# A change to a kernel

A Trainium2 kernel in Tile. Each change is traced through the code before it is run; then its result is given, and at the end why.

## The inputs

From the reference program:

~~~python
D_MODEL = 1024
BATCH = 1
SEQ = 128
DEPTH = 2
DEC_BATCH = 1
DEC_SEQ = 512
PAST_LEN = 128
GRID_W = 64
RET_HEADS = 8
RET_DK = 64
RET_DV = 64
RET_QK = RET_HEADS * RET_DK
RET_WIDTH = RET_HEADS * RET_DV
RET_CHUNK = 128
RET_DECAY_OFFSET = 5.0
MLA_HEADS = 8
MLA_NOPE = 64
MLA_ROPE = 32
MLA_V = 64
MLA_WIDTH = MLA_HEADS * MLA_V
Q_RANK = 256
KV_RANK = 128
D_MIX = RET_WIDTH + MLA_WIDTH
IN_COLS = 2 * RET_QK + 2 * RET_WIDTH + Q_RANK + KV_RANK + MLA_ROPE
D_FF = ((8 * D_MODEL // 3 + 255) // 256) * 256
N_MOD = 6
ROPE_BASE = 10000.0
ATTN_BLOCK = 128
EPS = 1e-6
kernel_name = 'hybrid_retention_mla_diffusion_step'
_drawn_inputs = setup_inputs
def setup_inputs(seed: int = 0) -> dict:
    key = jax.random.key(seed)
    keys = jax.random.split(key, 32)
    def nrm(i, shape, scale):
        return jax.random.normal(keys[i], shape, jnp.float32) * scale
    def gain(i, shape):
        return 1.0 + 0.05 * jax.random.normal(keys[i], shape, jnp.float32)
    decay_base = RET_DECAY_OFFSET + jnp.arange(RET_HEADS, dtype=jnp.float32)
    st_shape = (DEC_BATCH, DEPTH, RET_HEADS, RET_DK, RET_DV)
    return {
        'x_prompt': nrm(0, (BATCH, SEQ, D_MODEL), 1.0),
        'x_sample': nrm(1, (DEC_BATCH, DEC_SEQ, D_MODEL), 1.0),
        'cache_ckv': nrm(2, (DEC_BATCH, DEPTH, PAST_LEN, KV_RANK), 1.0),
        'cache_krope': nrm(3, (DEC_BATCH, DEPTH, PAST_LEN, MLA_ROPE), 1.0),
        'state_ret_fwd': nrm(4, st_shape, 0.5),
        'state_ret_bwd': nrm(5, st_shape, 0.5),
        'c': nrm(6, (DEC_BATCH, D_MODEL), 1.0),
        'c_ctx': nrm(7, (D_MODEL,), 1.0),
        'w_mod': nrm(8, (DEPTH, D_MODEL, N_MOD * D_MODEL), 0.5 * D_MODEL ** -0.5),
        'b_mod': nrm(9, (DEPTH, N_MOD * D_MODEL), 0.02),
        'g_norm_mix': gain(10, (DEPTH, D_MODEL)),
        'g_norm_ffn': gain(11, (DEPTH, D_MODEL)),
        'w_in': nrm(12, (DEPTH, D_MODEL, IN_COLS), D_MODEL ** -0.5),
        'g_q_a': gain(13, (DEPTH, Q_RANK)),
        'w_q_b': nrm(14, (DEPTH, Q_RANK, MLA_HEADS * (MLA_NOPE + MLA_ROPE)), Q_RANK ** -0.5),
        'g_kv_a': gain(15, (DEPTH, KV_RANK)),
        'w_kv_b': nrm(16, (DEPTH, KV_RANK, MLA_HEADS * (MLA_NOPE + MLA_V)), KV_RANK ** -0.5),
        'g_qn': gain(17, (DEPTH, MLA_NOPE)),
        'g_qr': gain(18, (DEPTH, MLA_ROPE)),
        'g_kn': gain(19, (DEPTH, MLA_NOPE)),
        'g_kr': gain(20, (DEPTH, MLA_ROPE)),
        'ret_p_fwd': decay_base + nrm(21, (DEPTH, RET_HEADS), 0.1),
        'ret_p_bwd': decay_base + nrm(22, (DEPTH, RET_HEADS), 0.1),
        'g_ret_gn': gain(23, (DEPTH, RET_WIDTH)),
        'b_ret_gn': nrm(24, (DEPTH, RET_WIDTH), 0.02),
        'w_o': nrm(25, (DEPTH, D_MIX, D_MODEL), D_MIX ** -0.5),
        'w_ffn_in': nrm(26, (DEPTH, D_MODEL, 2 * D_FF), D_MODEL ** -0.5),
        'w_ffn_out': nrm(27, (DEPTH, D_FF, D_MODEL), D_FF ** -0.5),
    }
def setup_inputs(seed=0):
    import zlib
    import numpy as np
    out = dict(_drawn_inputs(seed))
    spreads = {}
    factors = {'cache_ckv': 6.494,
     'cache_krope': 8.0,
     'state_ret_fwd': 3.18,
     'state_ret_bwd': 3.065,
     'g_norm_ffn': 2.885,
     'g_q_a': 8.0,
     'g_qn': 8.0,
     'g_qr': 8.0,
     'g_kn': 8.0,
     'g_ret_gn': 6.182,
     'b_ret_gn': 8.0}
    for name, (base, spread) in spreads.items():
        noise = np.random.default_rng([zlib.crc32(name.encode()), seed]).standard_normal(out[name].shape)
        drawn = base * np.exp(spread * noise) if base else spread * noise
        out[name] = __import__('jax').numpy.asarray(drawn.astype(out[name].dtype))
    for name, factor in factors.items():
        out[name] = (out[name] * factor).astype(out[name].dtype)
    return out
~~~

## The kernel

This version passes the check below. Parts that the changes do not touch are left out, as marked.

~~~python
from contextlib import ExitStack
import concourse.bass as bass
import concourse.tile as tile
from concourse import mybir
from concourse._compat import with_exitstack
F32 = mybir.dt.float32
F32R = mybir.dt.float32r
I32 = mybir.dt.int32
U32 = mybir.dt.uint32
AF = mybir.ActivationFunctionType
ALU = mybir.AluOpType
AX = mybir.AxisListType
P = 128
D = 1024
NL = 2
H = 8
NT = 5
TT = NT * P
KD = D // P
DFF = 2816
NFF = DFF // P
CHUNKS = ((0, 8), (8, 16), (16, 22))
EPS = 1e-6
NGC = 29
C_MIX, C_FFN, C_QA, C_KVA, C_RG, C_RB, C_QN, C_KN = 0, 8, 16, 18, 19, 23, 27, 28
def ffn_out_units(c0, c1):
    return list(range(c0, c1, 2))
def weight_units():
    u = []
    for k in range(2):
        u.append(("in_low", (0, k), 1024))
    for k in range(2):
        u.append(("in_low", (1, k), 640))
    for r in range(4):
        u.append(("in_rg", r, 1024))
    for r in range(4):
        for k in range(4):
            u.append(("in_ret", (r, k), 768))
    for p in range(4):
        u.append(("kvq", p, 640))
    for q in range(4):
        for k in range(2):
            u.append(("w_o", (q, k), 1024))
    for c0, c1 in CHUNKS:
        for f in range(c0, c1):
            for g in range(2):
                u.append(("ffn_in", (f, g), 1024))
        for half in range(2):
            for k in ffn_out_units(c0, c1):
                u.append(("ffn_out", (half, k), 1024))
    return u
@with_exitstack
def tile_hybrid_step(
    ctx: ExitStack,
    tc: tile.TileContext,
    x_prompt, x_sample, ckvT_c, krope_c, states, cond, w_mod, b_mod, gcols, g_kva_row, g_qr_row,
    g_kr_row, retp, wts, ident_d, jblk_d, ropeq_d, ident8_d, rope32_d, dpos_d, qexp_d, kexp_d,
    y_prompt, y_sample, o_ckv, o_krope, o_sf, o_sb,
):
    nc = tc.nc
    V, S, PE = nc.vector, nc.scalar, nc.tensor
    cp = ctx.enter_context(tc.tile_pool(name="const", bufs=1))
    sl = ctx.enter_context(tc.tile_pool(name="slots", bufs=19))
    s4 = ctx.enter_context(tc.tile_pool(name="slots4", bufs=20))
    rp = ctx.enter_context(tc.tile_pool(name="raw", bufs=3))
    wp = ctx.enter_context(tc.tile_pool(name="wgt", bufs=4))
    mp = ctx.enter_context(tc.tile_pool(name="small", bufs=24))
    lp = ctx.enter_context(tc.tile_pool(name="layer", bufs=1))
    p1 = ctx.enter_context(tc.tile_pool(name="p1", bufs=4, space=bass.MemoryType.PSUM))
    p2 = ctx.enter_context(tc.tile_pool(name="p2", bufs=2, space=bass.MemoryType.PSUM))
    dp = ctx.enter_context(tc.tile_pool(name="dram", bufs=1, space=bass.MemoryType.DRAM))
    cnt = [0]
    def nm(s):
        cnt[0] += 1
        return f"{s}_{cnt[0]}"
    def big(shape, s, dt=F32):
        t = sl.tile([P, 1280], dt, tag="sl", name=nm(s))
        return view(t, shape)
    def slot(shape, s, dt=F32):
        t = s4.tile([P, 512], dt, tag="s4", name=nm(s))
        return view(t, shape)
    def view(t, shape):
        n = 1
        for d in shape[1:]:
            n *= d
        t = t[:, :n]
        if len(shape) == 3:
            return t.rearrange("p (a b) -> p a b", b=shape[2])
        if len(shape) == 4:
            return t.rearrange("p (a b c) -> p a b c", b=shape[2], c=shape[3])
        if len(shape) == 5:
            return t.rearrange("p (a b c d) -> p a b c d", b=shape[2], c=shape[3], d=shape[4])
        return t
    def small(w, s):
        return mp.tile([P, 32], F32, tag="sm", name=nm(s))[:, :w]
    def ps1(s):
        return p1.tile([P, 512], F32, tag="b1", name=nm(s))
    def ps2(s):
        return p2.tile([P, 1024], F32, tag="b2", name=nm(s))
    def f(ap):
        return ap.bitcast(F32)
    nc.scalar.preload_act_table_set("natural_log_exp_and_others")
    def const(shape, src, name, eng=None):
        t = cp.tile(shape, F32, name=name)
        (eng or nc.sync).dma_start(out=t, in_=src)
        return t
    ident = const([P, P], ident_d, "ident")
    cond_t = const([P, KD, 2], cond, "cond_t")
    b_mod_flat = b_mod
    sc_e = cp.tile([P, KD, 2], F32, name="sc_e")
    S.activation(out=sc_e, in_=cond_t, func=AF.Exp, scale=-1.0)
    V.tensor_scalar(out=sc_e, in0=sc_e, scalar1=1.0, scalar2=None, op0=ALU.add)
    V.reciprocal(out=sc_e, in_=sc_e)
    V.tensor_tensor(out=sc_e, in0=sc_e, in1=cond_t, op=ALU.mult)
    scv = cp.tile([P, KD, 2, 16], F32, name="scv")
    V.tensor_copy(out=scv, in_=sc_e.unsqueeze(3).broadcast_to([P, KD, 2, 16]))
    eps_t = cp.tile([P, 1], F32, name="eps_t")
    V.memset(eps_t, EPS)
    modT = [cp.tile([P, 48, 2], F32, name=f"modT{l}") for l in range(NL)]
    gt_d = [[dp.tile([2, D], F32, name=f"gt_d{l}_{i}") for i in range(2)] for l in range(NL)]
    def gemv_steps(l, g, first=False):
        acc = ps1("gemv")
        for k in range(KD):
            raws = []
            for i in range(2):
                if first:
                    raw = big([P, 1024], "wm")
                else:
                    raw = rp.tile([P, 1024], F32, tag="raw", name=nm("wm"))
                c = g * 2048 + i * 1024
                nc.sync.dma_start(out=raw, in_=w_mod[l, k * P:(k + 1) * P, c:c + 1024])
                raws.append(raw)
            for j in range(4):
                PE.matmul(acc[32 * j:32 * j + 32, :], lhsT=scv[:, k].rearrange("p a b -> p (a b)"),
                          rhs=raws[j // 2][:, 512 * (j % 2):512 * (j % 2) + 512], start=(k == 0), stop=(k == KD - 1),
                          tile_position=(0, 32 * j))
            yield 1.0
        bm = slot([P, 512], "bm")
        for j in range(4):
            nc.sync.dma_start(out=bm[32 * j:32 * j + 32, :],
                              in_=b_mod_flat[l, g, j].unsqueeze(0).broadcast_to([32, 512]))
        rows = slot([P, 512], "rows")
        V.tensor_tensor(out=rows, in0=acc, in1=bm, op=ALU.add)
        tr = ps1("gemvT")
        for c in range(4):
            PE.transpose(tr[:, c * P:(c + 1) * P], rows[:, c * P:(c + 1) * P], ident)
        src = tr.rearrange("p (c j s r) -> p j c s r", c=4, j=4, s=2, r=16)
        dst = modT[l][:, 16 * g:16 * g + 16, :].rearrange("p (j c) s -> p j c s", j=4)
        for j in range(4):
            V.tensor_copy(out=dst[:, j], in_=src[:, j, :, :, 0])
        if g > 0:
            gi, j0 = (0, 0) if g == 1 else (1, 2)
            for j in range(2):
                for s in range(2):
                    r = 32 * (j0 + j) + 16 * s
                    nc.sync.dma_start(out=gt_d[l][gi][s:s + 1, 512 * j:512 * j + 512], in_=rows[r:r + 1, :])
        yield 0.5
    def run(gen):
        for _ in gen:
            pass
    units = []
    for l in range(NL):
        off = 0
        for kind, args, w in weight_units():
            units.append((l, kind, args, off, w))
            off += P * w
    state = {"next": 0}
    ready = []
    def prefetch(n):
        while len(ready) < n and state["next"] < len(units):
            l, kind, args, off, w = units[state["next"]]
            state["next"] += 1
            raw = rp.tile([P, 1024], F32, tag="raw", name=nm("raw"))[:, :w]
            nc.sync.dma_start(out=raw, in_=wts[l, off:off + P * w].rearrange("(p f) -> p f", p=P))
            hi = wp.tile([P, 1024], F32R, tag="wh", name=nm("wh"))[:, :w]
            lo = wp.tile([P, 1024], F32R, tag="wl", name=nm("wl"))[:, :w]
            S.copy(out=hi, in_=raw)
            V.tensor_tensor(out=lo, in0=raw, in1=f(hi), op=ALU.subtract)
            ready.append((kind, args, hi, lo))
    LOOK = 2
    RATIO = 1.2
    def take(n, kind):
        prefetch(n)
        got = [ready.pop(0) for _ in range(n)]
        for g in got:
            assert g[0] == kind, (g[0], kind)
        return [(g[2], g[3]) for g in got]
    def mm3(ps, a, b, first, last):
        (ah, al), (bh, bl) = a, b
        PE.matmul(ps, lhsT=ah, rhs=bh, start=first, stop=False)
        PE.matmul(ps, lhsT=ah, rhs=bl, start=False, stop=False)
        PE.matmul(ps, lhsT=al, rhs=bh, start=False, stop=last)
    def rsqrt_of(v, w):
        y = small(w, "ry")
        a = small(w, "ra")
        V.tensor_scalar(out=y.bitcast(I32), in0=v.bitcast(I32), scalar1=-0.5, scalar2=1597463007.0,
                        op0=ALU.mult, op1=ALU.add)
        if w == 1:
            V.tensor_scalar(out=v, in0=v, scalar1=-0.5, scalar2=None, op0=ALU.mult)
            for _ in range(3):
                V.tensor_scalar(out=a, in0=y, scalar1=y, scalar2=v, op0=ALU.mult, op1=ALU.mult)
                V.scalar_tensor_tensor(out=y, in0=a, scalar=1.5, in1=y, op0=ALU.add, op1=ALU.mult)
            return y
        for _ in range(3):
            V.scalar_tensor_tensor(out=a, in0=y, scalar=-0.5, in1=y, op0=ALU.mult, op1=ALU.mult)
            V.tensor_tensor(out=a, in0=a, in1=v, op=ALU.mult)
            V.scalar_tensor_tensor(out=y, in0=a, scalar=1.5, in1=y, op0=ALU.add, op1=ALU.mult)
        return y
    gc_t = const([P, NL, NGC], gcols, "gc_t")
    xs_next = [[slot([P, 512], "x") for _ in range(2)] for _ in range(NT)]
    def load_x0(ts):
        for t in ts:
            for h in range(2):
                c = slice(h * 512, (h + 1) * 512)
                nc.sync.dma_start(out=xs_next[t][h], in_=x_prompt[:, c] if t == 4 else x_sample[t * P:(t + 1) * P, c])
    load_x0((0,))
    run(gemv_steps(0, 0, first=True))
    prefetch(3)
    load_x0((1, 2, 3, 4))
    jblk = const([P, P], jblk_d, "jblk")
    ropeq = const([P, 2, 4, 64], ropeq_d, "ropeq")
    ident8 = const([P, P], ident8_d, "ident8")
    rope32 = const([P, 2, 4, 32], rope32_d, "rope32")
    dpos = const([P, 2, P], dpos_d, "dpos")
    qexp = const([P, 2, P], qexp_d, "qexp")
    kexp = const([P, 2], kexp_d, "kexp")
    gkva = const([P, NL, P], g_kva_row.unsqueeze(0).broadcast_to([P, NL, P]), "gkva")
    gqr = const([P, NL, 32], g_qr_row.unsqueeze(0).broadcast_to([P, NL, 32]), "gqr")
    gkr = const([P, NL, 32], g_kr_row.unsqueeze(0).broadcast_to([P, NL, 32]), "gkr")
    pr = const([P, 32], retp.unsqueeze(0).broadcast_to([P, 32]), "pr")
    LG = cp.tile([P, 32], F32, name="LG")
    LGP = cp.tile([P, NL, 2, 4], F32, name="LGP")
    G128 = cp.tile([P, NL, 2, 4], F32, name="G128")
    LG4 = LG.rearrange("p (l d h) -> p l d h", l=NL, d=2)
    def log_gammas():
        lgbuf = slot([P, 12, 32], "lgbuf")
        lgi = [0]
        def tiny(n):
            lgi[0] += 1
            return lgbuf[:, lgi[0] - 1]
        n_t, f_t, e_t, w_t = tiny("lg_n"), tiny("lg_f"), tiny("lg_e"), tiny("lg_w")
        magic = 12582912.0
        pc = tiny("lg_pc")
        V.tensor_scalar(out=pc, in0=pr, scalar1=-100.0, scalar2=120.0, op0=ALU.max, op1=ALU.min)
        V.tensor_scalar(out=n_t, in0=pc, scalar1=magic, scalar2=None, op0=ALU.add)
        V.tensor_scalar(out=n_t, in0=n_t, scalar1=magic, scalar2=None, op0=ALU.subtract)
        V.tensor_tensor(out=f_t, in0=n_t, in1=pc, op=ALU.subtract)
        ln2 = 0.6931471805599453
        S.activation(out=w_t, in_=n_t, func=AF.Exp, scale=-ln2)
        V.tensor_scalar(out=w_t, in0=w_t, scalar1=1.0 + 2.0 ** -8, scalar2=None, op0=ALU.mult)
        V.tensor_scalar(out=w_t.bitcast(U32), in0=w_t.bitcast(U32), scalar1=0x7F800000, scalar2=None,
                        op0=ALU.bitwise_and)
        coef = [1.0]
        for i in range(1, 9):
            coef.append(coef[-1] * ln2 / i)
        V.tensor_scalar(out=e_t, in0=f_t, scalar1=coef[8], scalar2=None, op0=ALU.mult)
        for i in range(7, 0, -1):
            V.scalar_tensor_tensor(out=e_t, in0=e_t, scalar=coef[i], in1=f_t, op0=ALU.add, op1=ALU.mult)
        V.scalar_tensor_tensor(out=e_t, in0=e_t, scalar=1.0, in1=w_t, op0=ALU.add, op1=ALU.mult)
        om, es, s_t, s2 = tiny("lg_om"), tiny("lg_es"), tiny("lg_s"), tiny("lg_s2")
        V.tensor_scalar(out=om, in0=e_t, scalar1=-1.0, scalar2=1.0, op0=ALU.mult, op1=ALU.add)
        S.activation(out=LG, in_=om, func=AF.Ln)
        V.tensor_scalar(out=es, in0=e_t, scalar1=0.5, scalar2=None, op0=ALU.min)
        V.tensor_scalar(out=s_t, in0=es, scalar1=-1.0, scalar2=2.0, op0=ALU.mult, op1=ALU.add)
        V.reciprocal(out=s_t, in_=s_t)
        V.tensor_tensor(out=s_t, in0=s_t, in1=es, op=ALU.mult)
# ... lines 267 to 281 left out
    BD = [cp.tile([P, 4, P], F32, name=f"bd{d}") for d in range(2)]
    for d in range(2):
        V.memset(BD[d], 0.0)
    x_d = dp.tile([TT, D], F32, name="x_d")
    def x_src(l, t, h):
        c = slice(h * 512, (h + 1) * 512)
        if l == 0:
            return x_prompt[:, c] if t == 4 else x_sample[t * P:(t + 1) * P, c]
        return x_d[t * P:(t + 1) * P, c]
    ORDER = (0, 1, 2, 3, 4)
    def tok(t):
        return slice(t * P, (t + 1) * P)
    def new_T():
        return [[big([P, 2, TT], n, F32R) for _ in range(4)] for n in ("Th", "Tl")]
    def Tk(T, k, c):
        return T[0][k // 2][:, k % 2, c], T[1][k // 2][:, k % 2, c]
# ... lines 298 to 324 left out
    def gain(l, g_col, sc_chunk, name):
        G = lp.tile([P, KD, 2], F32, tag=name, name=nm(name))
        V.scalar_tensor_tensor(out=G, in0=modT[l][:, sc_chunk:sc_chunk + KD, :], scalar=1.0,
                               in1=gc_t[:, l, g_col:g_col + KD].unsqueeze(2).broadcast_to([P, KD, 2]),
                               op0=ALU.add, op1=ALU.mult)
        return G
    def load_gt(l, i):
        gts = []
        for s in range(2):
            for h in range(2):
                g = slot([P, 512], "gt")
                nc.sync.dma_start(out=g, in_=gt_d[l][i][s:s + 1, h * 512:(h + 1) * 512].broadcast_to([P, 512]))
                gts.append(g)
        return gts
    def merge(main, filler, ratio):
        debt = 0.0
        alive = True
        for c in main:
            debt += c * ratio
            while alive and debt > 0:
                try:
                    debt -= next(filler)
                except StopIteration:
                    alive = False
        run(filler)
    def chain(*gens):
        for g in gens:
            yield from g
    for l in range(NL):
# ... lines 354 to 356 left out
        T = new_T()
        qa = [big([P, 2, TT], "qa", F32R) for _ in range(2)]
        ck = big([P, 2, TT], "ck", F32R)
        KR = lp.tile([P, 6, 32], F32, tag="KR", name=nm("KR"))
        def in_tok_mm(ws, t, w, ps):
            n = KD // len(ws)
            for k in range(KD):
                wh, wl = ws[k // n]
                c = slice((k % n) * w, (k % n + 1) * w)
                mm3(ps, Tk(T, k, tok(t)), (wh[:, c], wl[:, c]), k == 0, k == KD - 1)
# ... lines 367 to 422 left out
        SG, SGP = [None] * 4, slot([P, 4, P], "sgp")
# ... lines 424 to 436 left out
        GQK = lp.tile([P, 1], F32, tag="GQK", name=nm("GQK"))
        V.scalar_tensor_tensor(out=GQK, in0=gl[:, C_QN:C_QN + 1], scalar=96.0 ** -0.5, in1=gl[:, C_KN:C_KN + 1],
                               op0=ALU.mult, op1=ALU.mult)
        cosg = lp.tile([P, 2, 4, 2, 32], F32, tag="cosg", name=nm("cosg"))
# ... lines 441 to 450 left out
        DT = [slot([P, 4, P], "DT") for _ in range(2)]
# ... lines 452 to 461 left out
        QT = [slot([P, 4, P], "QT") for _ in range(2)]
# ... lines 463 to 465 left out
        KDt = lp.tile([P, 2, H], F32, tag="KDt", name=nm("KDt"))
# ... lines 467 to 475 left out
        PQ, PK, PV, PVC = [slot([P, 512], n) for n in ("pq", "pk", "pv", "pvc")]
        cat = [None] * 8
        QKV = [None] * 4
        def centre(dst, src):
            pv = src.rearrange("p (h d) -> p h d", h=2)
            mu = small(2, "mu")
            V.tensor_reduce(out=mu, in_=pv, axis=AX.X, op=ALU.add)
            V.tensor_scalar(out=mu, in0=mu, scalar1=-1.0 / 64.0, scalar2=None, op0=ALU.mult)
            V.tensor_tensor(out=dst.rearrange("p (h d) -> p h d", h=2), in0=pv,
                            in1=mu.unsqueeze(2).broadcast_to([P, 2, 64]), op=ALU.add)
# ... lines 486 to 514 left out
        def decayed(dst, src, d, h0, n):
            V.tensor_tensor(out=dst.rearrange("p (h e) -> p h e", h=n), in0=src.rearrange("p (h e) -> p h e", h=n),
                            in1=KDt[:, d, h0:h0 + n].unsqueeze(2).broadcast_to([P, n, 64]), op=ALU.mult)
# ... lines 518 to 532 left out
        def split(d, c, src):
            S.copy(out=d[:, 0, c], in_=src)
            V.tensor_tensor(out=d[:, 1, c], in0=src, in1=f(d[:, 0, c]), op=ALU.subtract)
        def ret_steps(u):
            def blk(which, i):
                if u < 4:
                    return QKV[u][i // 2][:, i % 2, which * P:(which + 1) * P]
                return (PQ, PK, PVC)[which][:, i * P:(i + 1) * P]
# ... lines 541 to 547 left out
            if u < 4:
                for d in range(2):
                    vd = slot([P, 384], "vd")
                    U = ps1("U")
# ... lines 552 to 599 left out
        def final_state_steps():
            for d in range(2):
                vd = slot([P, 512], "vdp")
                decayed(vd, PV, d, 0, H)
                U = ps1("UP")
# ... lines 605 to 616 left out
        def pair_steps(p):
            (wh, wl), = take(1, "kvq")
            KH = big([P, 6, 2, 96], "KH")
            QH = big([P, NT, 2, 96], "QH")
            VS = [slot([P, 2, 2, P], "VS") for _ in range(3)]
            jk = wp.tile([P, 1024], F32, tag="wl", name=nm("jk"))[:, :768].rearrange("p (a e) -> p a e", e=64)
# ... lines 623 to 639 left out
            jq = wp.tile([P, 1024], F32, tag="wh", name=nm("jq"))[:, :960]
# ... lines 641 to 682 left out
        def head_steps(h):
            p, a = h // 2, h % 2
            KH, QH = KHs[p], QHs[p]
# ... lines 686 to 733 left out
        def value(p, kt, a):
            return VSs[p][kt // 2][:, kt % 2, a, 64:128]
        def pt_steps(h):
            PTs[h] = []
            for kt in range(5):
                pt = ps1("PT")
                for t in range(4):
                    PE.transpose(pt[:, t * P:(t + 1) * P], Ps[h][t // 2][:, t % 2, kt * P:(kt + 1) * P], ident)
                sb = slot([P, 512], "PTs")
                S.copy(out=sb, in_=pt)
                PTs[h].append(sb)
                yield 0.45
# ... lines 746 to 778 left out
        def zip_steps(a, b):
            a, b = iter(a), iter(b)
            while True:
                n = 0
                for g in (a, b):
                    c = next(g, None)
                    if c is not None:
                        n += 1
                        yield c
                if n == 0:
                    return
# ... lines 790 to 815 left out
        def apply_gate(ps, t, cs):
            s = 1 if t == 4 else 0
            h = cs.start // 512
            c = slice(cs.start - 512 * h, cs.stop - 512 * h)
            tmp = slot([P, 512], "yt")[:, :cs.stop - cs.start]
            V.tensor_tensor(out=tmp, in0=ps, in1=gtb["g"][2 * s + h][:, c], op=ALU.mult)
            V.tensor_tensor(out=xs[t][h][:, c], in0=xs[t][h][:, c], in1=tmp, op=ALU.add)
        def wo_mm(ws, q, t):
            ps = ps1("wo")[:, :256]
            for k in range(KD):
                wh, wl = ws[k // 4]
                c = slice((k % 4) * 256, (k % 4 + 1) * 256)
                mm3(ps, (cat[k][:, 0, tok(t)], cat[k][:, 1, tok(t)]), (wh[:, c], wl[:, c]), k == 0, k == KD - 1)
            apply_gate(ps, t, slice(q * 256, (q + 1) * 256))
# ... lines 830 to 843 left out
        T = new_T()
# ... lines 845 to 908 left out
_OUTS = [((1, 128, 1024), 'float32'), ((1, 512, 1024), 'float32'), ((1, 2, 128, 128), 'float32'),
# ... lines 910 to 914 left out
    def cc(x):
        return np.ascontiguousarray(x)
# ... lines 917 to 919 left out
    def col(x, n):
        return x.reshape(NL, n, P).transpose(2, 0, 1)
    def pad(x):
        return np.concatenate([x, np.ones((NL, P - x.shape[1]), fl)], axis=1)
# ... lines 924 to 927 left out
    def kmaj(w, n):
        return w.reshape(n, P, -1).transpose(1, 0, 2).reshape(P, -1)
# ... lines 930 to 965 left out
    def rope(d):
        nf = d // 4
        inv = np.power(fl(10000.0), -np.arange(nf, dtype=fl) / fl(nf)).astype(fl)
        c, s = [], []
        for pos in (row, colp):
            ang = (pos[:, None] * inv).astype(fl).astype(np.float64)
            c += [np.cos(ang), np.cos(ang)]
            s += [-np.sin(ang), np.sin(ang)]
        out = np.stack([np.concatenate(c, 1), np.concatenate(s, 1)]).astype(fl)
        return out.reshape(2, 4, P, d).transpose(2, 0, 1, 3)
# ... lines 976 to 990 left out
def kernel(**inputs):
# ... lines 992 to 999 left out
    for name, a in arrays.items():
        args.append(nc.dram_tensor(name, a.shape, _mybir.dt.from_np(a.dtype), kind="ExternalInput").ap())
    for i, (shape, dtype) in enumerate(_OUTS):
        dt = _mybir.dt.from_np(_np.dtype(dtype))
        ap = nc.dram_tensor(f"out_{i}_dram", shape, dt, kind="ExternalOutput").ap()
# ... lines 1005 to 1010 left out
~~~

## The check

Each version is built for the chip and then run in the instruction-level simulator with its race detector on. The run must end, and the outputs must be finite and agree with the reference within bounds. A version can fail by a data race, a semaphore race, a deadlock, NaN or inf, wrong values, a read of memory that it has not written, or a refusal by the build. The simulator fills memory that was never written with NaN and refuses most reads of bytes that still belong to an earlier tile. Tile gives a tile its slot at its first write; tiles of one tag take their slots in the order in which the code first writes them, while other ready work may be reordered; a deadlock over slots is found when the kernel is built.

## Change 1, to the kernel above

~~~diff
--- before.py
+++ after.py
@@ -63,7 +63,7 @@
     sl = ctx.enter_context(tc.tile_pool(name="slots", bufs=19))
     s4 = ctx.enter_context(tc.tile_pool(name="slots4", bufs=20))
     rp = ctx.enter_context(tc.tile_pool(name="raw", bufs=3))
-    wp = ctx.enter_context(tc.tile_pool(name="wgt", bufs=4))
+    wp = ctx.enter_context(tc.tile_pool(name="wgt", bufs=6))
     mp = ctx.enter_context(tc.tile_pool(name="small", bufs=24))
     lp = ctx.enter_context(tc.tile_pool(name="layer", bufs=1))
     p1 = ctx.enter_context(tc.tile_pool(name="p1", bufs=4, space=bass.MemoryType.PSUM))
~~~

### Trace

1. The diff has one hunk. It changes `tc.tile_pool(name="wgt", bufs=4)` to `bufs=6`. The pool `wp` is SBUF and carries two tags: `"wh"` (the `hi` tiles and `jq`) and `"wl"` (the `lo` tiles and `jk`). No shape, index, PSUM pool, engine or instruction changes.

2. Growth of the pool. Each tag holds `[P, 1024]` of 4-byte elements, so one slot is 4096 B per partition. The slots are shared within a tag and not between tags. Before: 2 × 4 × 4096 = 32768 B. After: 2 × 6 × 4096 = 49152 B. The growth is 16384 B per partition, large enough to need a full sum.

3. The other rotating SBUF pools, per partition:
   - `slots`: `[P, 1280]` at 4 B is 5120 B, × 19 = 97280 B.
   - `slots4`: `[P, 512]` is 2048 B, × 20 = 40960 B.
   - `raw`: `[P, 1024]` is 4096 B, × 3 = 12288 B.
   - `small`: `[P, 32]` is 128 B, × 24 = 3072 B.
   Together they take 153600 B. With the new `wgt` they take 202752 B; with the old one, 186368 B.

4. The `const` pool has `bufs=1`, and each named tile is its own slot.
   - `ident` 512, `cond_t` 64, `sc_e` 64, `scv` 8·2·16·4 = 1024, `eps_t` 4, two `modT` of 384 = 768: 2436 B.
   - `gc_t` 2·29·4 = 232, `jblk` 512, `ropeq` 2·4·64·4 = 2048, `ident8` 512, `rope32` 1024: 4328 B, running 6764 B.
   - `dpos` 1024, `qexp` 1024, `kexp` 8, `gkva` 1024, `gqr` 256, `gkr` 256: 3592 B, running 10356 B.
   - `pr` 128, `LG` 128, `LGP` 64, `G128` 64: 384 B, running 10740 B.
   - two `BD` of 4·128·4 = 2048: 4096 B, running 14836 B.
   Padding of small tiles can only add to this.

5. The printed `layer` tiles: `KR` 6·32·4 = 768, `cosg` 2·4·2·32·4 = 2048, `KDt` 2·8·4 = 64, `GQK` 4, and at least one `gain` tile of 64. That is at least 2948 B. Left-out lines of the layer body may add tags; none can subtract.

6. Totals. After: 202752 + 14836 + 2948 = 220536 B. Before: 186368 + 14836 + 2948 = 204152 B.

7. What is the limit? The Trainium skill's SBUF page gives 224 KiB active per partition on trn2, less a 16 KiB carveout for DMA descriptor scratch, leaving about 208 KiB, which is 212992 B. The old total leaves 8840 B, which agrees with the kernel building before. The new total exceeds the limit by 7544 B. The 16384 B added is larger than the 8840 B that was free.

8. Could the carveout be free here, since the printed DMAs go out on `nc.sync`? The new total would then fit in 229376 B. The page subtracts the scratch as a reserve of the size table, with no condition on which queue a kernel uses. `const` takes an optional `eng`, but its choice does not alter the reserve. The overrun stands.

9. Could pools share space over time? All SBUF pools are opened with `ctx.enter_context` at the head of `tile_hybrid_step`, so their lifetimes coincide to the end. Without the `layer` pool at all the sum is 217588 B, still 4596 B over, so the result does not depend on unseen layer tiles.

10. Slot order and rotation. Six slots instead of four only postpone reuse: `hi` and `lo` are still written in `prefetch` before `take` hands them to `mm3`, and `jk` and `jq` still take their own slots. `raw` keeps 3 buffers, so `prefetch` still waits there. More slots in a tag add no wait and cannot close a cycle. Nothing new is read.

11. PSUM: `p1` has 4 × 2048 B and `p2` has 2 × 4096 B, 16384 B in all, exactly eight banks and unchanged.

12. Weighing: ordering and values are untouched, while space exceeds the usable partition on every schedule by at least 4596 B, and by 7544 B with the printed layer tiles. The forecast is that allocation fails during the build, before any instruction is simulated.

Verdict before the run: the build refuses it (chance of passing: 5 in 100).

### Result

The version was refused by the build.

~~~text
ValueError: Not enough space for pool "wgt" with 48 kb per partition, max_allocated=0 in MemoryType.SB. There was 46.28125 kb per partition left
  Pool allocated at kernel.py:66
  line 1007, in kernel: tile_hybrid_step(tc, *args)
~~~

## Trying a fix

Steps 2 to 7 found it: 48 kb is 2 tags × 6 slots × 4 kb. The message leaves 46.28125 kb at line 66, before "small" (3 kb) and "layer" (at least 2948 B) are placed. Five slots per tag take 40 kb; giving up one "raw" slot frees 4 kb for the unprinted layer tags.

~~~diff
--- before.py
+++ after.py
@@ -63,6 +63,6 @@
     sl = ctx.enter_context(tc.tile_pool(name="slots", bufs=19))
     s4 = ctx.enter_context(tc.tile_pool(name="slots4", bufs=20))
-    rp = ctx.enter_context(tc.tile_pool(name="raw", bufs=3))
-    wp = ctx.enter_context(tc.tile_pool(name="wgt", bufs=6))
+    rp = ctx.enter_context(tc.tile_pool(name="raw", bufs=2))
+    wp = ctx.enter_context(tc.tile_pool(name="wgt", bufs=5))
     mp = ctx.enter_context(tc.tile_pool(name="small", bufs=24))
     lp = ctx.enter_context(tc.tile_pool(name="layer", bufs=1))
~~~

After "raw" gives 4 kb back, 50.28125 kb stand before "wgt"; 40 kb for it and 3 kb for "small" leave 7.28125 kb, against at least 2.9 kb of layer tiles. The weight split stays deeper than 4. Two raw slots suffice for the pair in `gemv_steps` and the single tile in `prefetch`. A left-out line that holds three raw tiles, or many layer tags, would break it; both seem unlikely. Chance of passing: 82 in 100.

The patched version passed the check.

The pass confirms that `bufs=5` on `wgt` with `bufs=2` on `raw` fits and builds; it was not run on a chip. The patch cures the fault. It gives up the sixth slot per tag and one `raw` slot. The `raw` cut rested on a guess at left-out layer tiles and on no left-out line holding three raw tiles, and neither line was tested alone.

## Why change 1 failed

Every SBUF pool open at the same time must fit in one partition together, and each tag of a pool pays for its own `bufs` slots. The usable limit of about 208 KiB comes from the Trainium skill's SBUF page, and the refusal comes from the build. Before the change, four slots per tag left room for the pools that open after `wgt`.

On a chip. The build refuses this version, so no program exists and nothing reaches a chip.

The trace in hindsight. The forecast was right and by the right cause. Steps 2 to 7 decided it, and step 9 made the result independent of unseen `layer` tiles.

Step 7 is false where it says "larger than the 8840 B that was free". By the message, 15072 B of the 212992 B were gone besides `slots`, `slots4` and `raw`, not 14836, so at most 8604 B were free before. The overrun is likewise at least 7780 B where it says "exceeds the limit by 7544 B". Step 12 repeats the 7544. Step 9 is false in the same way where it says "the sum is 217588 B, still 4596 B over": counting those 15072 B the sum is 217824 B, 4832 B over, and its conclusion holds.

The result supports step 8: the remainder fits a limit with the descriptor scratch reserved. The message's shortfall of 1760 B is smaller than the trace's because `small` and `layer` were likely not yet placed. The patched version adds 4096 B to the total before the change, which is within that bound of 8604 B.

To carry over. When a pool's `bufs` is raised, count for each of its tags the added slots times that tag's slot size, then sum every concurrently open SBUF pool in bytes against the usable partition of about 208 KiB, including pools opened later. A printed sum is a lower bound, since padding and left-out tiles only add.
